# A change to a kernel

A Trainium2 kernel in raw Bass. Each change is traced through the code before it is run; then its result is given, and at the end why.

## The inputs

From the reference program:

~~~python
D_MODEL = 1024
BATCH = 1
SEQ = 512
DEPTH = 1
N_Q_HEADS = 8
N_KV_HEADS = 2
GROUP = N_Q_HEADS // N_KV_HEADS
HEAD_DIM = 64
ROT_DIM = HEAD_DIM // 4
ROPE_THETA = 500000.0
WINDOW = 128
ATTN_BLOCK = 128
ATTN_WIDTH = N_Q_HEADS * HEAD_DIM
KV_WIDTH = N_KV_HEADS * HEAD_DIM
HGRN_HEADS = 4
HGRN_KEY_DIM = 128
HGRN_VAL_DIM = 128
HGRN_KEY_WIDTH = HGRN_HEADS * HGRN_KEY_DIM
HGRN_WIDTH = HGRN_HEADS * HGRN_VAL_DIM
HGRN_CHUNK = 64
IN_SIZES = (ATTN_WIDTH, KV_WIDTH, KV_WIDTH,
            HGRN_KEY_WIDTH, HGRN_KEY_WIDTH, HGRN_WIDTH, HGRN_WIDTH,
            D_MODEL, D_MODEL)
IN_WIDTH = sum(IN_SIZES)
N_GROUPS = 4
EXPERTS_PER_GROUP = 8
N_EXPERTS = N_GROUPS * EXPERTS_PER_GROUP
TOP_K = 2
EXPERT_FF = 512
MOE_BLOCK = 128
NORM_EPS = 1e-6
CHUNK = 64
N_LEFT_CHUNKS = 8
BAND = (N_LEFT_CHUNKS + 1) * CHUNK
D_MIX = D_MODEL
D_ATTN = D_MIX // 2
N_HEADS = D_ATTN // HEAD_DIM
D_POOL = D_MIX - D_ATTN
POOL_WINDOWS = (2, 4, 8, 16)
N_POOL_GROUPS = len(POOL_WINDOWS)
def setup_inputs(seed=0):
    out = dict(first_inputs(seed))
    for name, value in second_inputs(seed + 1).items():
        if name != "x":
            out[name + "_2"] = value
    return out
def setup_inputs(seed=0):
    import zlib
    import numpy as np
    out = dict(_drawn_inputs(seed))
    spreads = {}
    factors = {'q_norm_w': 4.597,
     'k_norm_w': 7.335,
     'attn_sinks': 63.709,
     'hgrn_norm_w': 2.784,
     'b_router_group': 3.224,
     'q_norm_2': 7.971,
     'k_norm_2': 7.968}
    for name, (base, spread) in spreads.items():
        noise = np.random.default_rng([zlib.crc32(name.encode()), seed]).standard_normal(out[name].shape)
        drawn = base * np.exp(spread * noise) if base else spread * noise
        out[name] = __import__('jax').numpy.asarray(drawn.astype(out[name].dtype))
    for name, factor in factors.items():
        out[name] = (out[name] * factor).astype(out[name].dtype)
    return out
~~~

## The kernel

This version passes the check below. Parts that the changes do not touch are left out, as marked.

~~~python
from contextlib import ExitStack
import concourse.bass as bass
from concourse import mybir
ALU = mybir.AluOpType
ACT = mybir.ActivationFunctionType
AX = mybir.AxisListType
F32 = mybir.dt.float32
F32R = mybir.dt.float32r
I32 = mybir.dt.int32
U32 = mybir.dt.uint32
T, D, NB = 512, 1024, 4
EPS = 1e-6
# ... lines 13 to 29 left out
    def __init__(self, sem, by=1):
        self.sem, self.by, self.n, self.at, self.known = sem, by, 0, {}, False
# ... lines 32 to 34 left out
        assert self.known or key not in self.at, key
# ... lines 36 to 39 left out
class Port:
    def __init__(self, e):
        self.e, self.past = e, {}
    def wait_ge(self, sig, key):
        v = sig.value(key)
        if self.past.get(id(sig), 0) < v:
            self.past[id(sig)] = v
            self.e.wait_ge(sig.sem, v)
# ... lines 48 to 53 left out
class Banks:
# ... lines 55 to 57 left out
        self.lo, self.hi = 0, 8
    def span(self, lo, hi):
        self.lo, self.hi, self.at = lo, hi, lo
    def take(self, n=1):
        for _ in range(16):
            b = self.at
            if b % n == 0 and b + n <= self.hi and not any(self.held[b:b + n]):
                break
            self.at = self.at + 1 if self.at + 1 < self.hi else self.lo
        else:
            raise ValueError("no bank is free")
        self.at = b + n if b + n < self.hi else self.lo
        return self.hold(b, n)
# ... lines 71 to 75 left out
    def give(self, b, n=1):
        for i in range(n):
            self.held[b + i] = False
class Unit:
    def __init__(self, key, src, kc, n):
        self.key, self.src, self.kc, self.n = key, src, kc, n
# ... lines 82 to 84 left out
class Feed:
    def __init__(self, steps, units, first, ahead):
        self.steps, self.units, self.first, self.nh = steps, units, first, ahead
        self.split = self.taken = 0
# ... lines 89 to 96 left out
    def split_to(self, j):
        while self.split < min(j, len(self.units)):
            self.split_hi()
            self.split_lo()
# ... lines 101 to 111 left out
    def take(self, key):
        u = self.taken
        assert self.units[u].key == key, (self.units[u].key, key)
        self.split_to(u + (1 if self.spread else self.nh))
        self.taken += 1
        return self.first + u
# ... lines 118 to 171 left out
def make_plan(I):
    p1 = []
# ... lines 174 to 203 left out
def dense_steps(S, feed, key, nu, nbk, order=None):
    for ui in range(nu):
# ... lines 206 to 213 left out
def dense(*a):
    for _ in dense_steps(*a):
        pass
def staged(S, feed, key, order, ahead):
    for ui, i in order:
# ... lines 219 to 232 left out
def first_rows(S, feed):
    def split(u):
# ... lines 235 to 241 left out
    feed.split = 1
# ... lines 243 to 245 left out
    staged(S, feed, ("qa",), [(0, 0), (1, 0), (0, 1), (1, 1), (0, 2), (1, 2), (0, 3), (1, 3)],
           {(1, 0): turn_steps("n1", 1, 6) + [n2], (0, 1): [n3], (1, 1): turn_steps("n1", 2, 4), (0, 2): turn_steps("n1", 3, 6), (1, 2): [("split", 3)],
            (0, 3): [("split", 4)]})
def schedule_mixer1(S, p1):
    feed = Feed(S, p1, 0, 2)
    banks = Banks()
# ... lines 252 to 254 left out
    dense(S, feed, ("kv",), 2, 4)
    banks.span(4, 8)
    def attention():
# ... lines 258 to 264 left out
        for j in range(4):
            b = banks.take()
            S.append(("at_qT", j, b))
            banks.give(b)
        for j in range(2):
            b = banks.take()
            S.append(("at_kT", j, b))
            banks.give(b)
        yield 1
        for it in range(10):
            if it == 6:
                for h in (0, 1):
                    assert ("ev", ("fh",), h) in S
# ... lines 278 to 284 left out
            if it < 8:
                b = banks.take(2)
                S.append(("at_scores", it, b))
                banks.give(b, 2)
                yield 1
            if 0 <= it - 1 < 8:
                for kb in range(2 if (it - 1) // 2 else 1):
                    b = banks.take()
                    S.append(("at_turn", it - 1, kb, b))
                    banks.give(b)
            if it >= 2:
                b = banks.take()
                S.append(("at_values", it - 2, b))
                banks.give(b)
            if it == 8:
                for h in range(4):
                    S.append(("hg_log", h))
            yield 1
    def tail(h):
        S.append(("hg_tail1", h))
# ... lines 305 to 308 left out
        b = banks.take()
        S.append(("hg_tail3", h, b))
        banks.give(b)
        yield 1
        bs = banks.take()
        S.append(("hg_sums", h, bs))
        bo = banks.take()
        for c in range(4):
            S.append(("hg_state", h, c, bo, bs))
# ... lines 318 to 323 stand in the diff
        S.append(("hg_sum", h))
# ... lines 325 to 342 stand in the diff
        assert ("ev", ("gh",), 3) in S
        yield 1
        for h in range(4):
            S.append(("hg_k", h))
        S.append(("hg_zero",))
        todo = [(h, lv) for h in range(4) for lv in range(8)]
        tails, held = [], {}
        for i in range(len(todo) + 4):
            if 0 <= i - 2 < len(todo) and todo[i - 2][1] < 7:
                S.append(("hg_scaled", *todo[i - 2]))
            if i < len(todo) and todo[i][1] < 7:
                S.append(("hg_decay", *todo[i]))
            if 0 <= i - 3 < len(todo):
                held[i - 3] = banks.take()
                S.append(("hg_products", *todo[i - 3], held[i - 3]))
            if i >= 4:
                S.append(("hg_place", *todo[i - 4], held[i - 4]))
                banks.give(held[i - 4])
                if todo[i - 4][1] == 7:
                    tails.append(tail(todo[i - 4][0]))
            for q in list(tails):
                next(q, None)
            if i == 8:
                S.append(("at_high",))
# ... lines 367 to 370 left out
            yield from q
    def branch_a():
        S.append(("z_load", 0))
        u = feed.take(("ba", 0))
        for i in range(4):
# ... lines 376 to 399 stand in the diff
    for i in range(NB):
        at = S.index(("ev", ("wo", 0), i)) + 1
        S.insert(at, ("hn_half", i))
    dense(S, feed, ("wo", 1), 2, 4)
    assert feed.taken == len(p1)
# ... lines 405 to 410 left out
    for i in range(NB):
        at = S.index(("ev", ("wo", 1), i)) + 1
        S[at:at] = follow[i]
def schedule_moe(S, loop):
    banks = Banks()
    def one(*step):
        b = banks.take()
        S.append((*step, b))
        banks.give(b)
    if loop:
        S.append(("choose", 0))
    def product(kind, i):
        b = banks.take()
# ... lines 424 to 427 left out
        banks.give(b)
        return b
    def first_gate():
        b = banks.take()
# ... lines 432 to 435 left out
        banks.give(b)
# ... lines 437 to 441 left out
    def down(i):
        b = banks.take(2)
        S.append(("down", i, b))
        banks.give(b, 2)
# ... lines 446 to 467 left out
def schedule_opening(S, feed, tail):
    n = tail.index(next(q for q in tail if q[:3] == ("combine", NP - 1, 0)))
    home = {(0, 0): 4, (0, 1): 5, (1, 0): 0, (1, 1): 1, (2, 0): 6, (2, 1): 7, (3, 0): 2, (3, 1): 3}
    u, key = feed.first, ("ffn1", "g", 0, 0)
# ... lines 472 to 487 left out
    feed.split = 2
    return n
def first_gate_ffn(S, feed, pre, order):
    key = (pre, "g", 0, 0)
# ... lines 492 to 494 left out
        for ui, i in [(1, a), (1, b)] + rest:
# ... lines 496 to 498 left out
                S.extend([("ev", key, a), ("ev", key, b)] + turn_steps(pre, d, 4))
# ... lines 500 to 504 left out
        feed.taken = 2
    else:
        staged(S, feed, key, [(0, a), (0, b), (1, a), (1, b)] + rest,
               {(0, b): turn_steps(pre, c, 4), (1, a): turn_steps(pre, d, 6), (1, c): [("split", 3)]})
# ... lines 509 to 579 left out
def schedule_mixer2(S, feed, p4, first4, next_feed):
    banks = Banks()
# ... lines 582 to 589 left out
    feed.spread = True
# ... lines 591 to 696 left out
    next_feed.split = 2
def program(nc, I, out):
# ... lines 699 to 701 left out
    KB = 1024
# ... lines 703 to 711 left out
    with ctx:
        sigs = []
        def sig(name, by=1):
            s = Sig(ctx.enter_context(nc.semaphore(name)), by)
            sigs.append(s)
            return s
        PS = ctx.enter_context(nc.psum_tensor("PS", [128, 8, 512], F32))
        raw = [nc.alloc_sbuf_tensor_at(f"raw{i}", [128, 2048], F32, offset=ring + i * 8 * KB) for i in range(4)]
        hi = [nc.alloc_sbuf_tensor_at(f"hi{i}", [128, 2048], F32R, offset=ring + (4 + i) * 8 * KB) for i in range(2)]
        lo = [nc.alloc_sbuf_tensor_at(f"lo{i}", [128, 2048], F32R, offset=ring + (6 + i) * 8 * KB) for i in range(2)]
# ... lines 722 to 727 left out
        zsp = nc.dram_tensor("zsp", [16, 128, 512], F32)
        x_sb = at("x_sb", 0, [128, NB, D])
        C1 = at("C1", 16, [128, NC1])
        SM = at("SM", 19.25, [128, 184])
# ... lines 732 to 736 left out
        ident, ones = cst("ident"), cst("ones")
# ... lines 738 to 748 left out
        ssa, msa, warm = SM[:, 164:168], SM[:, 168:172], SM[:, 172:173]
# ... lines 750 to 787 left out
        hss = at("hss", 31.5, [128, 16])
# ... lines 789 to 792 left out
        zw = [[at(f"zw{c}{w}", o[w], [128, 4, 512]) for w in range(2)] for c, o in enumerate(((40, 56), (112, 120)))]
        zr = [[zw[c][q % 2][:, q // 2, :] for q in range(8)] for c in range(2)]
# ... lines 795 to 811 left out
        SG, HF, HT = (at(n, 124 + 2 * i, [128, 4, 128]) for i, n in enumerate(("SG", "HF", "HT")))
        ro = [0]
        def rt(n):
            o = ro[0]
            ro[0] += n
            assert ro[0] <= 1600
# ... lines 818 to 828 left out
        xs_f2 = [at(f"xs{tb}_ffn2", o, [128, D]) for tb, o in enumerate((104, 88, 84, 80))]
# ... lines 830 to 837 left out
        A11, A2l, S1, S2, S3, S4 = ([at(f"{n}{w}", o, [128, 4, 256], F32R) for w, o in zip("hl", os)] for n, os in (
# ... lines 839 to 846 left out
        qn, kn, v2 = (at(n, 80 + 8 * i, [128, NB, 512]) for i, n in enumerate(("qn2", "kn2", "v2")))
# ... lines 848 to 850 left out
        P2 = [[at(f"P2{i}{k}", o, [128, 4, 128]) for k, o in enumerate(os)]
              for i, os in enumerate(((136.5, 138.5, 140.5, 24), (26, 28, 30, 92.25)))]
# ... lines 853 to 858 left out
        a2h, a2l = at("a2h", 64, [128, 4, T], F32R), at("a2l", 72, [128, 4, T], F32R)
        W0 = [at(f"PP{i}", 80 + 2.0625 * i, [128, 16 + T]) for i in range(2)]
        dd = [at(f"dd{i}", 84.25 + 2 * i, [128, T]) for i in range(4)]
        ot = at("ot", 32, [128, NB, D])
        d_ident, d_first, d_const, d_late, d_out = (sig("d_" + n, 16) for n in ("ident", "first", "const", "late", "out"))
# ... lines 864 to 870 stand in the diff
        a_hi, v_lo = sig("a_rounded"), sig("v_rest")
        p_mm, a_ev, v_ev = sig("p_product"), sig("a_evicted"), sig("v_evicted")
        p_at, a_at, v_at = sig("p_attn"), sig("a_attn"), sig("v_attn")
        p_hg, a_hg, v_hg, g_hg = sig("p_hgrn"), sig("a_hgrn"), sig("v_hgrn"), sig("g_hgrn")
        p_rt, a_rt, v_rt, g_rt = sig("p_route"), sig("a_route"), sig("v_route"), sig("g_route")
        a_sum, v_sum, v_made = sig("a_sum"), sig("v_sum"), sig("v_made")
        p_m2, a_m2, v_m2, g_m2 = sig("p_mix2"), sig("a_mix2"), sig("v_mix2"), sig("g_mix2")
        class Moe:
            def __init__(self, n, loop):
                self.loop = loop
                self.w = [sig(f"{n}d_w{i}", 16) for i in range(12)] if loop else d_w
                self.p, self.a, self.v = sig(n + "p_moe"), sig(n + "a_moe"), sig(n + "v_moe")
        p1, p2, p3, p4, p5, l3, l5 = make_plan(I)
        U = p1 + p2 + p3 + p4 + p5
        first_moe, first3 = len(p1), len(p1) + len(p2)
# ... lines 886 to 890 left out
        for j, q in enumerate(U):
# ... lines 892 to 903 left out
        def place_ffn(first, n, loads, at_raw, at_hl):
            held = []
            for j, q in enumerate(loads):
# ... lines 907 to 912 left out
            for j in range(n):
                u = U[first + j]
                u.hi, u.lo = hi[j % 2], lo[j % 2]
                u.hl_free = at_hl[j] if j < 2 else [U[first + j - 2].done]
                if u.src is None:
                    b = blocks(u.key[0], u.key[2])
                    u.raw = {"T2": XW, "T4": U[b[1]].raw, "T1": U[b[0]].raw}[u.made]
        def raw_ends(loads):
            return [raw_done([q for q in loads if q.raw is raw[r]][-1]) for r in range(4)]
        def place(first, n, raws, his, los, at_raw, at_hl):
            for j in range(n):
                u = U[first + j]
                r, h = j % len(raws), j % len(his)
                u.raw, u.hi, u.lo = raws[r], his[h], los[h]
                u.raw_free = at_raw[r] if j < len(raws) else split_events(first + j - len(raws))
                u.hl_free = at_hl[h] if j < len(his) else [U[first + j - len(his)].done]
        for group, first, n in ((p1, 0, len(p1)), (p2, first_moe, len(p2)), (p3, first3, len(p3)), (p5, first5, len(p5))):
            for j in range(n):
                key = group[j].key
                ui = sum(1 for q in group[:j] if q.key == key)
                if group is not p2:
# ... lines 934 to 937 left out
                    group[j].done = (p_mm, (key, ui, 0 if key[0] == "ffn2" and key[1] in "gu" and key[2:] == (0, 0) else nbk - 1))
# ... lines 939 to 970 left out
        before, experts, experts_again, after = [], [], [], []
# ... lines 972 to 1002 left out
        def normed_rows(port, name, tb, k):
            if tb is None:
                tb = NORMS[name][3][3]
            port.wait_ge(a_norm, (name, "h", tb, k // 4))
            port.wait_ge(v_norm, (name, "l", tb, k // 4))
        def operand(key):
            n = key[0]
            if n in ("ba", "bh"):
                xh, xl = (aTh, aTl) if n == "ba" else (hTh, hTl)
                def ready(port, k, i):
                    port.wait_ge(a_hg, ("aT" if n == "ba" else "hTh", k))
                    port.wait_ge(v_hg, ("aTl" if n == "ba" else "hTl", k))
# ... lines 1015 to 1045 left out
        def sp_program(sp):
# ... lines 1047 to 1049 left out
            def load(u, w):
                q = U[u]
                dst = q.raw[:, 0:q.kc * q.n].rearrange("p (k n) -> p k n", k=q.kc)
# ... lines 1053 to 1087 left out
            sp.wait_ge(d_z[0], 14)
            sp.wait_ge(d_z[1], 15)
        def sp_again(sp):
            e = sp.e
            for j, q in enumerate(p2):
                u = first_moe + j
                if j >= 12:
                    sp.wait_ge(again.p, p2[earlier_unit(j)].key)
                dst = q.raw[:, 0:q.kc * q.n].rearrange("p (k n) -> p k n", k=q.kc)
                e.dma_start(dst, q.src).then_inc(*again.w[q.slot](u))
# ... lines 1098 to 1112 stand in the diff
                e.dma_start(WR[:, :, :], I["w_router"]).then_inc(*d_r(1))
                e.dma_start(BR[:, :], I["b_router"].partition_broadcast(128)[:, 0, :]).then_inc(*d_r(2))
            todo = {"z_load": z_load, "r_load": r_load}
            for name, *a in before + experts:
                if name in todo:
# ... lines 1118 to 1126 left out
            for w, name in enumerate(("q_norm_2", "k_norm_2")):
# ... lines 1128 to 1147 left out
        def pe_moe(pe, m, freed, todo):
# ... lines 1149 to 1176 left out
            def gu(kind, i, h, b):
# ... lines 1178 to 1181 left out
                for kk in range(4):
# ... lines 1183 to 1220 left out
        def pe_program(pe):
# ... lines 1222 to 1244 left out
            def seven(n, p, pr, t, u):
                q = U[u]
                b = 4 + t if pr in (1, 5, 6) else 6 + t
                h, l = (x[:, 0:2048].rearrange("p (k n) -> p k n", k=4) for x in (q.hi, q.lo))
# ... lines 1249 to 1256 left out
                for k in range(4):
                    left_ready(pe, n, p, pr, k, t)
                    g = pr in (2, 3, 4, 6)
                    e.matmul(PS[:, b, :], xh[:, k, c], h[:, k, :], start=k == 0 and not g, stop=False, skip_group_check=g)
                    e.matmul(PS[:, b, :], xh[:, k, c], l[:, k, :], start=False, stop=False, skip_group_check=g)
# ... lines 1262 to 1279 stand in the diff
                    if kk == q.kc // 2 and u in halved:
                        pe.wait_ge(a_hi, u)
                        pe.wait_ge(v_lo, u)
                    c = slice(i * 128, i * 128 + 128)
                    if still:
                        e.matmul(o, xh[:, k, c], h[:, kk, :], start=s0, stop=False)
                        e.matmul(o, xh[:, k, c], l[:, kk, :], start=False, stop=False)
                        x = e.matmul(o, xl[:, k, c], h[:, kk, :], start=False, stop=s1)
                    else:
# ... lines 1289 to 1295 stand in the diff
            def at_qT(j, b):
                pe.wait_ge(v_at, "x2")
                taken(b)
                for i in range(NB):
                    x = e.transpose(PS[:, b, i * 128:i * 128 + 128], qkn[:, i, 2 * j:2 * j + 2, :].rearrange("p h d -> p (h d)"),
# ... lines 1301 to 1344 left out
            def hg_products(h, lv, b):
                taken(b)
                if lv == 7:
                    pe.wait_ge(v_ev, (("qh",), h))
                    pe.wait_ge(a_hg, ("k", h))
# ... lines 1350 to 1365 left out
            def hg_sums(h, b):
                pe.wait_ge(a_ev, (("ih",), 3))
                pe.wait_ge(a_hg, ("KN", h))
# ... lines 1369 to 1386 left out
            def hg_turn(h, b):
# ... lines 1388 to 1511 left out
        def act_moe(act, m, todo):
            e = act.e
            def cols(g, c, b):
# ... lines 1515 to 1518 left out
                e.activation(XG[g % 2][:, c, :], PS[:, b, :], ACT.Copy, scale=n2p[:, c:c + 1]).then_inc(*m.a(("XG", g, c)))
# ... lines 1520 to 1529 left out
            def down(i, b):
# ... lines 1531 to 1534 left out
                for h in range(2):
                    e.activation(YH[:, h, :], PS[:, b + h, :], ACT.Copy, scale=ws[:, i % 8:i % 8 + 1]).then_inc(*m.a(("YH", i, h)))
            todo.update({"cols": cols, "hidden": hidden, "turn_h": turn_h, "down": down})
        def act_program(act):
            e = act.e
            def rounded(u, part=None):
# ... lines 1541 to 1549 left out
                e.copy(q.hi[:, a:b], q.raw[:, a:b]).then_inc(*a_hi((u, 0) if part == 0 else u))
            def half(name, tb):
                x_ready(act, name, tb, 0)
                e.activation(NORMS[name][0][tb][:, 0:512], x_sb[:, tb, 0:512], ACT.Square,
                             accum_out=ssa[:, tb:tb + 1]).then_inc(*a_norm((name, "sqa", tb)))
            def normed(name, tb):
                c = slice(tb, tb + 1)
                x_ready(act, name, tb, 1)
                e.activation(NORMS[name][0][tb][:, 512:1024], x_sb[:, tb, 512:1024], ACT.Square,
                             accum_out=ss4[:, c]).then_inc(*a_norm((name, "sq", tb)))
                act.wait_ge(v_norm, (name, "ms", tb))
                e.activation(sd4[:, c], ms4[:, c], ACT.Sqrt).then_inc(*a_norm((name, "sd", tb)))
            rooted = normed
            def turned(name, tb, b):
                th = NORMS[name][1]
                for h in range(2):
# ... lines 1566 to 1568 left out
                    e.copy(th[:, 4 * h:4 * h + 4, tb * 128:tb * 128 + 128],
                           PS[:, b + h, :].rearrange("p (k t) -> p k t", k=4)).then_inc(*a_norm((name, "h", tb, h)))
# ... lines 1571 to 1582 left out
            def table():
                e.activation(warm, ones[:, 0:1], ACT.Sqrt).then_inc(*a_norm("table"))
            def norm(name, tb):
                c = slice(tb, tb + 1)
                x_ready(act, name, tb, 0)
                e.activation(NORMS[name][0][tb], x_sb[:, tb, :], ACT.Square, accum_out=ss4[:, c]).then_inc(*a_norm((name, "sq", tb)))
                act.wait_ge(v_norm, (name, "ms", tb))
                e.activation(sd4[:, c], ms4[:, c], ACT.Sqrt).then_inc(*a_norm((name, "sd", tb)))
            def warm_up():
                act.wait_ge(v_norm, "warm")
                e.activation(warm, warm, ACT.Sqrt).then_inc(*a_norm("warm"))
# ... lines 1594 to 1598 left out
            def bounds():
                act.wait_ge(v_at, "le0")
                e.activation(le0, le0, ACT.Exp).then_inc(*a_at("le0"))
                act.wait_ge(v_at, "le1")
                e.activation(le1, le1, ACT.Exp).then_inc(*a_at("le1"))
            zs = [0]
            def ev(key, i):
                n = key[0]
                if n in by_scalar or n in by_both or (n in ("ffn1", "ffn2") and key[1] == "g") or (n == "in2" and key[1] != 0):
                    act.wait_ge(p_mm, (key, 1, i))
# ... lines 1609 to 1613 left out
                elif n == "qh":
                    e.activation(qh[:, i, :], o, ACT.Tanh, scale=0.5).then_inc(*a_ev(done))
                elif n == "fh":
                    e.activation(bb[:, i, :], o, ACT.Tanh, scale=0.5).then_inc(*a_ev(done))
                elif n == "ih":
                    e.copy(vh[:, i, :], o).then_inc(*a_ev(done))
                elif n == "gh":
                    act.wait_ge(a_at, "cos")
                    e.activation(gs[:, i, :], o, ACT.Tanh, scale=0.5).then_inc(*a_ev(done))
                elif n in ZS:
                    c = zs[0]
                    zs[0] += 1
                    if c >= 2:
                        act.wait_ge(d_z[c % 2], c - 2)
                    e.copy(stg[c % 2][:, :], o).then_inc(*a_ev(done))
                    act.wait_ge(a_ev, done)
                    e.dma_start(zsp[c, :, :], stg[c % 2][:, :]).then_inc(*d_z[c % 2](c))
                elif n == "bh":
                    c = key[1]
                    act.wait_ge(v_ev, ("m", c, i))
                    e.activation(mTh[:, 4 * c + i, :], zr[c][2 * i], ACT.Copy, scale=0.5).then_inc(*a_ev(("mT", 4 * c + i)))
                elif n in ("ffn1", "ffn2"):
# ... lines 1636 to 1647 left out
                    elif key[1] == "u" and key[2:] != (0, 0):
                        _, _, p, cut = key
                        act.wait_ge(v_ev, (key, i))
                        if p and cut == 0:
                            act.wait_ge(p_mm, ((n, "s", p - 1), 6, 1))
# ... lines 1653 to 1665 left out
            def at_square():
# ... lines 1667 to 1673 left out
                e.activation(QS[:, :], QS[:, :], ACT.Sqrt).then_inc(*a_at("sd"))
# ... lines 1675 to 1680 left out
            def at_scores(it, b):
# ... lines 1682 to 1685 left out
                for q in range(4):
                    e.activation(s[:, q, :], s[:, q, :], ACT.Exp, bias=c[:, 12 + q:13 + q],
                                 accum_out=c[:, 8 + q:9 + q]).then_inc(*a_at(("exp", it, q)))
                e.activation(c[:, 4:8], c[:, 4:8], ACT.Exp).then_inc(*a_at(("es", it)))
            def at_turn(it, kb, b):
                act.wait_ge(p_at, ("tr", it, kb))
                if it >= 2:
                    act.wait_ge(p_at, ("val", it - 2))
                e.copy(pTb[it % 2][:, kb, :, :].rearrange("p h q -> p (h q)"), PS[:, b, :]).then_inc(*a_at(("pT", it, kb)))
            def at_values(it, b):
                n, j = it // 2, it % 2
# ... lines 1697 to 1708 stand in the diff
                act.wait_ge(p_at, ("kT", 1))
                e.activation(cum[:, h, :], bb[:, h, :], ACT.Ln, bias=lb[:, h:h + 1]).then_inc(*a_hg(("ln", h)))
            def hg_k(h):
                act.wait_ge(p_at, ("val", 7))
                e.activation(kh[:, h, :], bb[:, h, :], ACT.Identity, scale=-1.0, bias=oml[:, h:h + 1]).then_inc(*a_hg(("k", h)))
            def hg_decay(h, lv):
                e_ = E[(7 * h + lv) % 4]
                act.wait_ge(v_hg, ("d", h, lv))
                e.activation(e_[:, :], e_[:, :], ACT.Exp).then_inc(*a_hg(("dec", h, lv)))
            def hg_tail1(h):
# ... lines 1719 to 1723 left out
                e.activation(QB[:, :], b3, ACT.Exp).then_inc(*a_hg(("QB", h)))
                act.wait_ge(v_hg, ("TK", h))
                e.activation(TK[:, :], TK[:, :], ACT.Exp, scale=-1.0).then_inc(*a_hg(("TK", h)))
                e.activation(eb[:, :], bv[:, :, 127], ACT.Exp).then_inc(*a_hg(("eb", h)))
            def at_high():
                act.wait_ge(a_at, ("o", 7))
                act.wait_ge(p_at, ("val", 7))
                for c in range(4):
                    e.copy(aTh[:, c, :], attnT[:, c, :]).then_inc(*a_hg(("aT", c)))
            def hg_tail3(h, b):
# ... lines 1734 to 1736 left out
                e.copy(KN[:, :, :].rearrange("p c k -> p (c k)"), PS[:, b, 0:384]).then_inc(*a_hg(("KN", h)))
            def hg_out(h, bo):
                act.wait_ge(v_hg, ("ho", h))
                act.wait_ge(p_hg, ("KT", h))
                e.activation(TK[:, :], ho[:, h, :, :].rearrange("p c v -> p (c v)"), ACT.Square).then_inc(*a_hg(("sq", h)))
# ... lines 1742 to 1750 stand in the diff
            def hn_half(tb):
                act.wait_ge(v_ev, (("wo", 0), tb))
                e.activation(sqd[:, tb, :], x_sb[:, tb, 0:512], ACT.Square, accum_out=sh4[:, tb:tb + 1]).then_inc(*a_norm(("hn", "half", tb)))
            def norm_hn(tb):
                act.wait_ge(v_ev, (("wo", 1), tb))
                e.activation(sqd[:, 4 + tb, :], x_sb[:, tb, 512:1024], ACT.Square, accum_out=ss4[:, tb:tb + 1]).then_inc(*a_norm(("hn", "sq", tb)))
                act.wait_ge(v_norm, ("hn", "ms", tb))
                e.activation(sd4[:, tb:tb + 1], ms4[:, tb:tb + 1], ACT.Sqrt).then_inc(*a_norm(("hn", "sd", tb)))
# ... lines 1759 to 1762 left out
            def hn_high(tb):
                act.wait_ge(v_norm, ("hn", "rs", tb))
                e.activation(hnh[:, tb, :].rearrange("t (k p) -> t k p", k=8), x_sb[:, tb, :].rearrange("t (p k) -> t k p", k=8),
                             ACT.Copy, scale=rs4[:, tb:tb + 1]).then_inc(*a_rt(("hnh", tb)))
            def route():
                act.wait_ge(v_rt, "dlg")
                e.activation(dlg, dlg, ACT.Exp).then_inc(*a_rt("dlg"))
                act.wait_ge(v_rt, "e2")
# ... lines 1771 to 1777 stand in the diff
            todo.update({"hi": rounded, "half": half, "normed": normed, "rooted": rooted, "table": table})
            def act_steps(steps):
                for name, *a in steps:
                    if name in todo:
                        todo[name](*a)
            act_steps(before + experts)
            yield act_steps, {}
            def m2_norm(w):
# ... lines 1786 to 1792 left out
                e.activation(qs, qs, ACT.Sqrt).then_inc(*a_m2(("sd", w)))
            def m2_T(w, j, b):
                act.wait_ge(p_m2, ("T", w, j))
                act.wait_ge(d_b, "pool")
                e.activation((q2T, k2T)[w][:, j, :], PS[:, b, :], ACT.Copy, scale=qkw[:, w:w + 1]).then_inc(*a_m2(("T", w, j)))
            def m2_scores(n):
# ... lines 1799 to 1802 left out
                for q in range(4):
                    e.activation(s[:, q, :], s[:, q, :], ACT.Exp, bias=c[:, 4 + q:5 + q],
# ... lines 1805 to 1810 left out
            def m2_values(n, b):
# ... lines 1812 to 1814 left out
                act.wait_ge(p_mm, (("in2", 2), 1, 3))
                e.copy(a2h[:, 2 * j:2 * j + 2, q], PS[:, b, 0:256].rearrange("p (c q) -> p c q", c=2)).then_inc(*a_m2(("ah", n)))
            def m2_pooled(gi, b):
                act.wait_ge(p_m2, ("pool", gi))
                act.wait_ge(p_mm, (("in2", 2), 1, 3))
                e.activation(pTh[:, gi, :], PS[:, b, :], ACT.Copy, scale=psc[:, gi:gi + 1]).then_inc(*a_m2(("pTh", gi)))
            todo = {"sum": sum_hi, "sum_hi": sum_hi, "half": half, "normed": normed, "turned": turned, "turn_hidden": turn_hidden, "ev": ev, "m2_norm": m2_norm, "m2_T": m2_T, "m2_scores": m2_scores,
                    "m2_turn": m2_turn, "m2_values": m2_values, "m2_pooled": m2_pooled, "hi": todo["hi"]}
# ... lines 1823 to 1882 left out
        def dve_program(dve):
            e = dve.e
            def rest(u, part=None):
# ... lines 1886 to 1892 left out
                e.tensor_tensor(q.lo[:, a:b], q.raw[:, a:b], q.hi[:, a:b].bitcast(F32), ALU.subtract).then_inc(*v_lo(key))
            def half(name, tb):
                dve.wait_ge(a_norm, (name, "sqa", tb))
                e.tensor_scalar(msa[:, tb:tb + 1], ssa[:, tb:tb + 1], 1.0 / D, EPS, ALU.mult, ALU.add).then_inc(*v_norm((name, "msa", tb)))
            def rooted(name, tb):
                c = slice(tb, tb + 1)
                dve.wait_ge(a_norm, (name, "sq", tb))
# ... lines 1900 to 1902 left out
                dve.wait_ge(a_norm, (name, "sd", tb))
                e.reciprocal(rs4[:, c], sd4[:, c]).then_inc(*v_norm((name, "rs", tb)))
            def scaled(name, tb):
                c = slice(tb, tb + 1)
                dve.wait_ge(v_norm, (name, "rs", tb))
# ... lines 1908 to 1920 left out
            def turned(name, tb, b):
                _, th, tl, _ = NORMS[name]
                k, t = (slice(0, 4), slice(4, 8)), slice(tb * 128, tb * 128 + 128)
                for h in range(2):
                    dve.wait_ge(a_norm, (name, "h", tb, h))
# ... lines 1926 to 1939 left out
            def sum_(n, p, w):
                if w == "S3":
                    first_rows_ready(n, p)
                    if p:
                        dve.wait_ge(p_mm, ((n, "s", p - 1), 6, 1))
# ... lines 1945 to 1981 left out
            def seven_x(n, p, pr, t):
                r, c = QUARTER[pr]
                v = x_sb[:, 2 * r + t, c * 512:c * 512 + 512]
                dve.wait_ge(p_mm, ((n, "s", p), pr, t))
# ... lines 1986 to 1989 left out
            def norm(name, tb):
                c = slice(tb, tb + 1)
                dve.wait_ge(a_norm, (name, "sq", tb))
                e.tensor_scalar(ms4[:, c], ss4[:, c], 1.0 / D, EPS, ALU.mult, ALU.add).then_inc(*v_norm((name, "ms", tb)))
                dve.wait_ge(a_norm, (name, "sd", tb))
                e.reciprocal(rs4[:, c], sd4[:, c]).then_inc(*v_norm((name, "rs", tb)))
                dve.wait_ge(v_norm, (name, "rs", tb))
# ... lines 1997 to 1999 left out
            def warm_up():
                e.memset(warm, 1.0).then_inc(*v_norm("warm"))
# ... lines 2002 to 2027 left out
            def bounds():
# ... lines 2029 to 2037 left out
                e.reciprocal(lsum, lsum).then_inc(*v_at("lrec"))
# ... lines 2039 to 2046 left out
            def ev(key, i):
# ... lines 2048 to 2054 left out
                elif n == "qa":
                    dve.wait_ge(p_mm, (key, 1, i))
                    e.tensor_copy(qkn[:, i, 0:8, :].rearrange("p h d -> p (h d)"), o).then_inc(*v_ev(done))
                elif n == "ba":
                    c = key[1]
                    z = zr[c][2 * i]
                    dve.wait_ge(p_mm, (key, 0, i))
                    dve.wait_ge(a_ev, ("z", c, 2 * i))
                    e.scalar_tensor_tensor(out=z, in0=z, scalar=1.0, in1=o, op0=ALU.add, op1=ALU.mult).then_inc(*v_ev(done))
                elif n == "bh":
                    c = key[1]
                    z0, z1 = zr[c][2 * i], zr[c][2 * i + 1]
                    dve.wait_ge(p_mm, (key, 0, i))
# ... lines 2068 to 2070 left out
                    dve.wait_ge(v_ev, (("ba", c), i))
# ... lines 2072 to 2075 left out
                elif n == "wo":
                    v = x_sb[:, i, key[1] * 512:key[1] * 512 + 512]
                    dve.wait_ge(p_mm, (key, 1, i))
                    e.tensor_tensor(v, v, o, ALU.add).then_inc(*v_ev(done))
                elif n in ("ffn1", "ffn2") and key[1] == "u":
                    _, _, p, cut = key
                    dve.wait_ge(p_mm, (key, 1, i))
# ... lines 2083 to 2111 left out
                elif n in ("ffn1", "ffn2") and key[1] == "d":
                    v = x_sb[:, i, key[3] * 512:key[3] * 512 + 512]
                    dve.wait_ge(p_mm, (key, 1, i))
                    dve.wait_ge(v_sum, ("x", n, NS - 1, {(0, 0): 1, (0, 1): 6, (1, 0): 4, (1, 1): 5}[i // 2, key[3]], i % 2))
                    e.scalar_tensor_tensor(out=v, in0=o, scalar=0.5, in1=v, op0=ALU.mult, op1=ALU.add).then_inc(*v_ev(done))
                elif n == "in2" and key[1] == 0:
                    dve.wait_ge(p_mm, (key, 1, i))
                    e.tensor_copy(qn[:, i, :], o).then_inc(*v_ev(done))
            def at_square():
# ... lines 2121 to 2126 left out
                dve.wait_ge(a_at, "sd")
                e.reciprocal(QS[:, :], QS[:, :]).then_inc(*v_at("rq"))
# ... lines 2129 to 2171 left out
            def at_weights(it):
# ... lines 2173 to 2178 left out
                e.reciprocal(c[:, 16:20], c[:, 8:12]).then_inc(*v_at(("rl", it)))
# ... lines 2180 to 2190 left out
            def hg_scan(h):
                dve.wait_ge(a_hg, ("ln", h))
                e.tensor_tensor_scan(cum[:, h, :], M1[:, 256:768], cum[:, h, :], 0.0, ALU.mult, ALU.add).then_inc(*v_hg(("scan", h)))
            def hg_decay(h, lv):
# ... lines 2195 to 2199 left out
                dve.wait_ge(a_hg, ("k", 3))
# ... lines 2201 to 2206 left out
            def hg_scaled(h, lv):
# ... lines 2208 to 2211 left out
                dve.wait_ge(a_hg, ("dec", h, lv))
                dve.wait_ge(a_hg, ("k", h))
# ... lines 2214 to 2227 left out
            def hg_tail1(h):
                bv = cum[:, h, :].rearrange("p (n w) -> p n w", w=128)
                if h:
                    dve.wait_ge(v_hg, ("hs", h - 1))
# ... lines 2232 to 2235 left out
            def hg_tail2(h):
                dve.wait_ge(a_hg, ("QB", h))
                e.tensor_tensor(QB[:, :], QB[:, :], qh[:, h, :], ALU.mult).then_inc(*v_hg(("QB", h)))
                dve.wait_ge(a_hg, ("TK", h))
                e.tensor_tensor(TK[:, :], TK[:, :], kh[:, h, :], ALU.mult).then_inc(*v_hg(("TKk", h)))
            def at_low(c):
                dve.wait_ge(a_hg, ("aT", c))
                e.tensor_tensor(aTl[:, c, :], attnT[:, c, :], aTh[:, c, :].bitcast(F32), ALU.subtract).then_inc(*v_hg(("aTl", c)))
            def hg_state(h, c, bo, b):
# ... lines 2245 to 2251 left out
                else:
                    dve.wait_ge(p_hg, ("o", h, c))
                    dve.wait_ge(a_hg, ("eb", h))
# ... lines 2255 to 2260 left out
            def hg_sum(h):
                hs = hss[:, 4 * h:4 * h + 4]
                dve.wait_ge(a_hg, ("sq", h))
                e.tensor_reduce(hs, TK[:, :].rearrange("p (c v) -> p c v", c=4), AX.X, ALU.add).then_inc(*v_hg(("hs", h)))
            def hg_var(a, b):
                hs = hss[:, 4 * a:4 * b]
                dve.wait_ge(v_hg, ("hs", b - 1))
# ... lines 2268 to 2274 stand in the diff
            def hg_turn(h, b):
                dve.wait_ge(a_hg, ("hTh", h))
                e.scalar_tensor_tensor(out=hTl[:, h, :], in0=PS[:, b, :], scalar=hnw, in1=hTh[:, h, :].bitcast(F32), op0=ALU.mult,
                                       op1=ALU.subtract).then_inc(*v_hg(("hTl", h)))
            def norm_hn(tb):
                c = slice(tb, tb + 1)
                if tb == 0:
                    dve.wait_ge(a_norm, ("hn", "half", 3))
                    e.tensor_scalar(sh4, sh4, D * EPS, None, ALU.add).then_inc(*v_norm(("hn", "half")))
                    dve.wait_ge(v_norm, ("hn", "half"))
                dve.wait_ge(a_norm, ("hn", "sq", tb))
                e.tensor_scalar(ms4[:, c], ss4[:, c], sh4[:, c], 1.0 / D, ALU.add, ALU.mult).then_inc(*v_norm(("hn", "ms", tb)))
                dve.wait_ge(a_norm, ("hn", "sd", tb))
                e.reciprocal(rs4[:, c], sd4[:, c]).then_inc(*v_norm(("hn", "rs", tb)))
# ... lines 2289 to 2299 left out
            def logits(tb):
                dve.wait_ge(p_rt, ("lg", tb))
                dve.wait_ge(v_norm, ("hn", "rs", tb))
# ... lines 2303 to 2305 left out
            def make_ones():
                dve.wait_ge(d_const, 5)
                e.tensor_copy(OU[:, 0:128], ones).then_inc(*v_rt(("ou", 0)))
# ... lines 2309 to 2323 left out
            def route():
# ... lines 2325 to 2338 left out
                for k, o in enumerate((o1, o2)):
# ... lines 2340 to 2357 left out
                e.reciprocal(gsum, gsum).then_inc(*v_rt("pg"))
# ... lines 2359 to 2362 left out
                e.reciprocal(den, den).then_inc(*v_rt("rden"))
# ... lines 2364 to 2392 left out
            def m2_norm(w):
# ... lines 2394 to 2400 left out
                dve.wait_ge(a_m2, ("sd", w))
                e.reciprocal(qs, qs).then_inc(*v_m2(("rq", w)))
# ... lines 2403 to 2456 left out
            def m2_weights(n):
# ... lines 2458 to 2461 left out
                e.reciprocal(c[:, 12:16], c[:, 8:12]).then_inc(*v_m2(("rl", n)))
# ... lines 2463 to 2587 left out
def kernel(**inputs):
# ... lines 2589 to 2614 left out
    I = {n: nc.dram_tensor("in_" + n, a.shape, mybir.dt.from_np(a.dtype), kind="ExternalInput").ap()
# ... lines 2616 to 2620 left out
~~~

## The check

Each version is built for the chip and then run in the instruction-level simulator with its race detector on. The run must end, and the outputs must be finite and agree with the reference within bounds. A version can fail by a data race, a semaphore race, a deadlock, NaN or inf, wrong values, a read of memory that it has not written, or a refusal by the build. The simulator fills memory that was never written with NaN and refuses most reads of bytes that still belong to an earlier tile.

## Change 1, to the kernel above

~~~diff
--- before.py
+++ after.py
@@ -318,6 +318,8 @@
             if c == 2:
                 banks.give(bs)
             yield 1
+        if h == 3:
+            S.extend([("z_sig", 0, 0), ("ev", ("ba", 0), 0), ("ev", ("ba", 0), 1), ("hg_table",)])
         S.append(("hg_out", h, bo))
         banks.give(bo)
         yield 1
@@ -325,18 +327,27 @@
         yield 1
         if h < 2:
             return
-        heads = (0, 1, 2) if h == 2 else (3,)
-        S.append(("hg_var", heads[0], heads[-1] + 1))
-        yield 1
-        for q in heads:
-            S.append(("hg_scale", q))
+        if h == 2:
+            S.append(("hg_var", 0, 3))
             yield 1
-            if h == 2:
-                yield 1
-            b = banks.take()
-            S.append(("hg_turn", q, b))
-            banks.give(b)
-        yield 1
+            for q in range(3):
+                S.append(("hg_scale", q))
+                yield 2
+                b = banks.take()
+                S.append(("hg_turn", q, b))
+                banks.give(b)
+            yield 1
+            return
+        assert ("mm", ("ba", 0), 0, 3, u_bh - 1) in S and feed.first + feed.split == u_bh + 1
+        u = feed.take(("bh", 0))
+        assert u == u_bh
+        S.extend([("hi", u + 1, 0), ("hg_var", 3, 4), ("hi", u + 1, 1)])
+        S.extend(("mm", ("bh", 0), 0, i, u, 0, 3) for i in range(2))
+        S.extend([("hg_scale", 3), ("ev", ("ba", 0), 2), ("ev", ("ba", 0), 3), ("lo", u + 1, 0)])
+        S.append(("hg_turn", 3, banks.take()))
+        S.extend([("lo", u + 1, 1), ("z_load", 1), ("r_load",), ("z_sig", 0, 1)])
+        S.extend(("mm", ("bh", 0), 0, i, u, 0, 3) for i in range(2, 4))
+        feed.split += 1
     def hgrn():
         for h in range(4):
             S.append(("hg_scan", h))
@@ -376,24 +387,22 @@
             S.append(("mm", ("ba", 0), 0, i, u))
             feed.ahead(i)
             yield 1
+    u_bh = feed.first + next(j for j, q in enumerate(p1) if q.key == ("bh", 0))
     main = [dense_steps(S, feed, (n,), 2, 4) for n, _, _ in INP[2:]] + [branch_a()]
     feed.spread = True
     interleave(main, chain(attention(), hgrn()))
     feed.spread = False
-    S.append(("z_sig", 0))
+    S.extend(("mm", ("bh", 0), 0, i, u_bh, 3, 4) for i in range(4))
+    u = u_bh + 2
+    S.extend([("ev", ("bh", 0), 0), ("hi", u, 0), ("ev", ("bh", 0), 1), ("hi", u, 1), ("ev", ("bh", 0), 2), ("z_sig", 1, 0), ("ev", ("bh", 0), 3),
+              ("z_sig", 1, 1)])
+    feed.split += 1
+    u = feed.take(("ba", 1))
     for i in range(4):
-        S.append(("ev", ("ba", 0), i))
-    S.append(("r_load",))
-    S.append(("z_load", 1))
-    u = feed.take(("bh", 0))
-    for i in range(4):
-        S.append(("mm", ("bh", 0), 0, i, u))
-        if i == 3:
-            feed.split_to(feed.taken + 2)
-        S.append(("ev", ("bh", 0), i))
-        if i == 1:
-            S.append(("z_sig", 1))
-    dense(S, feed, ("ba", 1), 1, 4)
+        S.append(("mm", ("ba", 1), 0, i, u))
+        S.append(("ev", ("ba", 1), i))
+        if i < 2:
+            S.append(("lo", u + 1, i))
     dense(S, feed, ("bh", 1), 1, 4)
     S.append(("ones",))
     dense(S, feed, ("wo", 0), 2, 4)
@@ -864,7 +873,7 @@
         d_x = [sig(f"d_x{i}", 16) for i in range(NB)]
         d_w = [sig(f"d_w{i}", 16) for i in range(12)]
         d_z = [sig(f"d_z{i}", 16) for i in range(2)]
-        d_zr = [sig(f"d_zr{i}", 16) for i in range(2)]
+        d_zr = [sig(f"d_zr{i}", 16) for i in range(4)]
         d_row = {n: sig("d_row_" + n, 16) for n in ("n1", "ffn1", "n2", "ffn2")}
         d_r, d_b, d_bt = sig("d_router", 16), sig("d_small", 16), sig("d_bias", 16)
         p_norm, a_norm, v_norm = sig("p_turned"), sig("a_norm"), sig("v_norm")
@@ -1098,15 +1107,14 @@
         def pool_program(pool):
             e = pool.e
             def z_load(c):
-                pool.wait_ge(d_z[0], 14)
-                pool.wait_ge(d_z[1], 15)
+                pool.wait_ge(d_z[0], (10, 14)[c])
+                pool.wait_ge(d_z[1], (11, 15)[c])
                 if c == 0:
                     pool.wait_ge(p_mm, (("zb1",), 1, 3))
                 else:
                     pool.wait_ge(v_hg, ("hTl", 3))
-                    pool.wait_ge(a_ev, ("z", 0, 7))
                 for w in range(2):
-                    e.dma_start(zw[c][w][:, :, :], zsp[8 * w + 4 * c:8 * w + 4 * c + 4, :, :].rearrange("i p n -> p i n")).then_inc(*d_zr[w](c))
+                    e.dma_start(zw[c][w][:, :, :], zsp[8 * w + 4 * c:8 * w + 4 * c + 4, :, :].rearrange("i p n -> p i n")).then_inc(*d_zr[2 * c + w](c))
             def r_load():
                 pool.wait_ge(v_hg, ("hTl", 3))
                 e.dma_start(n2p[:, :], I["norm2_w"].rearrange("o (p k) -> p (o k)", k=8)).then_inc(*d_r(0))
@@ -1262,18 +1270,19 @@
                     x = e.matmul(PS[:, b, :], xl[:, k, c], h[:, k, :], start=False, stop=k == 3, skip_group_check=g)
                 x.then_inc(*p_mm(((n, "s", p), pr, t)))
                 freed[b] = [(v_sum, ("x", n, p, pr, t))]
-            def mm(key, ui, i, u):
+            def mm(key, ui, i, u, a=0, b=None):
                 q = U[u]
                 xh, xl, still, ready = operand(key)
                 first = (u, 0) if u in halved else u
                 pe.wait_ge(a_hi, first)
                 pe.wait_ge(v_lo, first)
-                if ui == 0:
+                b = q.kc if b is None else b
+                if ui == 0 and a == 0:
                     taken(i)
                 h, l = (x[:, 0:q.kc * q.n].rearrange("p (k n) -> p k n", k=q.kc) for x in (q.hi, q.lo))
                 o = PS[:, i, 0:q.n if still else 512]
                 k0 = 4 * ui
-                for kk in range(q.kc):
+                for kk in range(a, b):
                     k = k0 + kk
                     s0, s1 = k == 0, q.last and kk == q.kc - 1
                     ready(pe, k, i)
@@ -1289,7 +1298,8 @@
                         e.matmul(o, h[:, kk, c], xh[:, k, :], start=s0, stop=False)
                         e.matmul(o, h[:, kk, c], xl[:, k, :], start=False, stop=False)
                         x = e.matmul(o, l[:, kk, c], xh[:, k, :], start=False, stop=s1)
-                x.then_inc(*p_mm((key, ui, i)))
+                if b == q.kc:
+                    x.then_inc(*p_mm((key, ui, i)))
             def ev(key, i):
                 scalar = key[0] in by_scalar or (key[0] in ("ffn1", "ffn2") and key[1] == "g") or (key[0] == "in2" and key[1] != 0)
                 freed[i] = [(a_ev if scalar else v_ev, (key, i))]
@@ -1697,12 +1707,13 @@
                 act.wait_ge(p_at, ("val", it))
                 e.copy(attnT[:, 2 * j:2 * j + 2, n * 128:n * 128 + 128],
                        PS[:, b, 0:256].rearrange("p (c q) -> p c q", c=2)).then_inc(*a_at(("o", it)))
-            def z_sig(c):
-                for w in range(2):
-                    act.wait_ge(d_zr[w], c)
-                    for i in range(4):
-                        q = 2 * i + w
-                        e.activation(zr[c][q], zr[c][q], ACT.Tanh, scale=0.5).then_inc(*a_ev(("z", c, q)))
+            def z_sig(c, w):
+                act.wait_ge(d_zr[2 * c + w], c)
+                for i in range(4):
+                    q = 2 * i + w
+                    e.activation(zr[c][q], zr[c][q], ACT.Tanh, scale=0.5).then_inc(*a_ev(("z", c, q)))
+            def hg_table():
+                e.activation(warm, ones[:, 0:1], ACT.Sqrt).then_inc(*a_norm("hg_table"))
             def hg_log(h):
                 act.wait_ge(v_hg, ("fg", h))
                 act.wait_ge(p_at, ("qT", 3))
@@ -1742,9 +1753,7 @@
             def hg_var(a, b):
                 hs = hss[:, 4 * a:4 * b]
                 act.wait_ge(v_hg, ("ms", a))
-                e.activation(hs, hs, ACT.Ln).then_inc(*a_hg(("hl", a)))
-                act.wait_ge(a_hg, ("hl", a))
-                e.activation(hs, hs, ACT.Exp, scale=-0.5).then_inc(*a_hg(("he", a)))
+                e.activation(hs, hs, ACT.Sqrt).then_inc(*a_hg(("sd", a)))
             def hg_turn(h, b):
                 act.wait_ge(p_hg, ("hT", h))
                 e.activation(hTh[:, h, :], PS[:, b, :], ACT.Copy, scale=hnw).then_inc(*a_hg(("hTh", h)))
@@ -1771,7 +1780,7 @@
                 e.activation(e2, e2, ACT.Exp).then_inc(*a_rt("e2"))
             todo = {"warm": warm_up, "norm": norm, "turned": turned, "rope": rope, "bounds": bounds, "ev": ev, "at_square": at_square, "at_qT": at_qT,
                     "at_kT": at_kT, "at_scores": at_scores, "at_turn": at_turn, "at_values": at_values,
-                    "hg_log": hg_log, "hg_k": hg_k, "z_sig": z_sig, "hg_decay": hg_decay, "hg_tail1": hg_tail1, "at_high": at_high,
+                    "hg_log": hg_log, "hg_k": hg_k, "z_sig": z_sig, "hg_table": hg_table, "hg_decay": hg_decay, "hg_tail1": hg_tail1, "at_high": at_high,
                     "hg_tail3": hg_tail3, "hg_out": hg_out, "hg_var": hg_var, "hg_turn": hg_turn, "hn": norm_hn,
                     "hn_turn": hn_turn, "hn_half": hn_half, "hnh": hn_high, "route": route}
             act_moe(act, main, todo)
@@ -2268,7 +2277,11 @@
                 e.tensor_scalar(hs, hs, 1.0 / 128, 4 * EPS, ALU.mult, ALU.add).then_inc(*v_hg(("ms", a)))
             def hg_scale(h):
                 dve.wait_ge(v_ev, (("gh",), 3))
-                dve.wait_ge(a_hg, ("he", 3 if h == 3 else 0))
+                if h in (0, 3):
+                    hs = hss[:, 4 * h:4 * h + (12 if h == 0 else 4)]
+                    dve.wait_ge(a_hg, ("sd", h))
+                    e.reciprocal(hs, hs).then_inc(*v_hg(("rs", h)))
+                dve.wait_ge(v_hg, ("rs", 3 if h == 3 else 0))
                 for c in range(4):
                     e.scalar_tensor_tensor(out=ho[:, h, c, :], in0=ho[:, h, c, :], scalar=hss[:, 4 * h + c:4 * h + c + 1],
                                            in1=gs[:, c, h * 128:h * 128 + 128], op0=ALU.mult, op1=ALU.mult).then_inc(*v_hg(("hn", h, c)))
~~~

### Trace

1. Hunks in order.
- tail(3) gains `z_sig 0,0`, two `ba` evictions and `hg_table` before `hg_out`.
- tail(2) keeps heads 0 to 2. tail(3) gains an inlined `bh` start: PSUM banks 0 to 3, ring unit `u_bh + 1`, and `hg_turn 3` on a held bank.
- The main sequence after `interleave` is rewritten.
- `d_zr` grows from 2 to 4 semaphores.
- `z_load` waits for 10/11 or 14/15, drops `("z", 0, 7)`, and indexes `d_zr[2 * c + w]`.
- `mm` takes a k range `a, b` and increments only at the end.
- ACT `z_sig(c, w)`, new `hg_table`, and `hg_var` with one Sqrt. DVE `hg_scale` adds a reciprocal over `hss`.

2. Order of the tails. Could PE reach the new `bh` products before `hg_turn 2`, whose output they need? `todo` has 32 entries, so i runs 0 to 35. Tail 2 is appended at i = 27 and tail 3 at i = 35. Tail 3 gets one `next`, which emits `hg_tail1` and `hg_tail2`. The rest comes through the visible `yield from q`, whose loop header is left out. Taken in list order, tail 2 ends first. In the first pass `ready(pe, k, i)` with k = 0, 1, 2 then needs only heads 0, 1, 2, all earlier in S. Head 3 is needed only by the `3, 4` pass, after `hg_turn 3`. No cycle appears.

3. The builder assertion. `feed.first + feed.split == u_bh + 1` needs `bh` 0 split and nothing further. `branch_a` takes `ba` 0 and calls `feed.ahead(i)` after each product, i = 3 included, with no yield between. With spread on, `take` asks for `split_to(u + 1)`, so `feed.take(("bh", 0))` adds no split. Whether main is exhausted by then depends on `interleave`, which is left out; tail 3 is the last piece of the other chain.

4. Feed count. Call `bh` 0 unit B. Split stands at B+1, the tail's `+= 1` makes B+2, and the one after interleave makes B+3. `feed.take(("ba", 1))` has index B+1 and asks for B+3, so nothing is split twice. Hi and lo of B+1 are emitted in the tail. Hi of B+2 is in the `bh` eviction list, and its lo is `("lo", u + 1, i)` with u = B+1. `dense(... ("bh", 1) ...)` takes B+2 and splits on to B+4, the first `wo` unit among them. Every unit has both parts before its product.

5. Ring reuse. Unit B+1 shares hi/lo with B-1, whose `done` is `(p_mm, (("ba",0),0,3))`, asserted to be in S already. Unit B+2 shares with B, whose `done` key is `(("bh",0),0,3)`. It is incremented by the `3, 4` pass for i = 3, which stands before `("hi", u, 0)` in S. That pass needs `hTh 3` and `hTl 3`, emitted earlier, so ACT waiting there is not a loop.

6. Split accumulation, banks 0 to 3. First pass i = 0: `a == 0` gives `taken(0)`, which waits for `v_ev (("ba",0),0)`. k = 0 starts, k = 1 and 2 add, and `s1` is false. There is no increment since `b` is 3. Second pass: kk = 3, `s0` false, stop if `q.last`, increment because `b == q.kc`. For i = 2 the taking waits for `ev ba 2`, placed just before `lo`. Does anything clear the bits in between? The Trainium skill's PSUM page says `first_mm` clears only its own bank and written quadrants. `hg_turn 3` takes from `span(4, 8)`, so the partial sums survive. Part 1 of a halved unit is waited for at kk = 2, inside the first pass, with kc 4.

7. `banks.take()` for `hg_turn 3` is never given back. Does a later taker run out? `take` skips held banks, so one of four is lost. No later taker is printed, and lines 405 to 410 are left out; a pair still fits beside one held bank in either pair. An unreleased bank creates no hazard by itself.

8. z staging. c = 0 reads `zsp[0:4]` and `zsp[8:12]`. Increments for c = 10 and 11 are waited for. ACT issues store c only after `d_z[c % 2]` shows c - 2, so each semaphore has one DMA in flight and count 10 covers 0, 2, 4, 6, 8, 10. Stores 12 to 15 touch other rows. c = 1 reads rows 4 to 7 and 12 to 15, with waits 14 and 15. Destination `zw[0]` at 40 and 56 KiB still waits for the last `zb1` product. If `stg` lay there, stores 12 to 15 would now collide; its address is left out.

9. The dropped wait on `("z", 0, 7)`. It kept c = 1's DMA off semaphores that ACT had yet to wait on for c = 0. Now `d_zr[0]`, `[1]` serve c = 0 and `[2]`, `[3]` serve c = 1, with the key made and waited on as the same c. Did it also guard 112 to 128 KiB, where SG and HF lie? `v_hg ("hTl", 3)` follows `a_hg ("hTh", 3)`, hence ACT's earlier work (a strict FIFO queue), the PE transposes and `hg_sum 3` on DVE. z_sig(0, 1) touches only `zw[0]`. `r_load` keeps its own wait and now follows stronger ones.

10. z consumers. `ev ba` 0 and 1 read `zr[0][0]` and `zr[0][2]`; z_sig(0, 0) makes q = 0, 2, 4, 6. `ev bh` needs odd q, made by z_sig(0, 1) earlier in S. Chunk 1: z_sig(1, 0) and (1, 1) precede `ev ba 1`. `d_zr` for c = 1 comes from a Pool step before them. DVE at `ev ba 0` waits for ACT's z_sig, which waits only for the DMA; PE then waits for DVE. No ring of waits.

11. `hg_var` and `hg_scale`. DVE makes `ms`, ACT waits for `("ms", a)` and increments `("sd", a)` with a = 0 or 3. DVE waits for `("sd", 0)`, inverts `hss[:, 0:12]`, increments `("rs", 0)` and waits for it before using the scalar, which the vector page's stale-scalar warning demands. Heads 1 and 2 wait for `rs 0`. Head 3 takes `hss[:, 12:16]` under its own keys. Reciprocal of Sqrt equals the former Exp(-0.5 Ln), and the `4 * EPS` term is unchanged.

12. `hg_table` writes `warm` from `ones[:, 0:1]`, as `table` does. Nothing printed reads `warm` as a result. `ones` is in C1; DVE's `make_ones` waits for `d_const 5`. ACT at this point stands behind many DVE and PE products, though the wait that covers `ones` is in left-out lines. The accesses are legal for ScalarE.

13. Weighing. Every printed wait has an earlier producer in S, the split count closes, and the new semaphores remove the sharing that the old wait protected. Riskiest is the partial `bh` accumulation held open across head 3's turn, closed by `if ui == 0 and a == 0: taken(i)` together with `s0 = k == 0`. Residual doubt lies with the `stg` address, the load that covers `ones`, and the assertion under `interleave`. The forecast is that the version passes.

Verdict before the run: it passes the check (chance of passing: 80 in 100).

### Result

The version passed the check. It also gave the right result on a Trainium2 chip.

## Why change 1 passed

A near version failed with a semaphore race:

~~~text
SemaphoreRace: Pool (I-6251) increments semaphore 124:d_zr1 from 16 to 32 and is not ordered after Activation (I-1679)'s wait for it >= 16, which can be met by Pool (I-6246) (incremented it to 16) and also by this update: on hardware the wait may pass after either.
~~~

From that version to this one:

~~~diff
--- before.py
+++ after.py
@@ -874,5 +874,5 @@
         d_w = [sig(f"d_w{i}", 16) for i in range(12)]
         d_z = [sig(f"d_z{i}", 16) for i in range(2)]
-        d_zr = [sig(f"d_zr{i}", 16) for i in range(2)]
+        d_zr = [sig(f"d_zr{i}", 16) for i in range(4)]
         d_row = {n: sig("d_row_" + n, 16) for n in ("n1", "ffn1", "n2", "ffn2")}
         d_r, d_b, d_bt = sig("d_router", 16), sig("d_small", 16), sig("d_bias", 16)
@@ -1115,5 +1115,5 @@
                     pool.wait_ge(v_hg, ("hTl", 3))
                 for w in range(2):
-                    e.dma_start(zw[c][w][:, :, :], zsp[8 * w + 4 * c:8 * w + 4 * c + 4, :, :].rearrange("i p n -> p i n")).then_inc(*d_zr[w](c))
+                    e.dma_start(zw[c][w][:, :, :], zsp[8 * w + 4 * c:8 * w + 4 * c + 4, :, :].rearrange("i p n -> p i n")).then_inc(*d_zr[2 * c + w](c))
             def r_load():
                 pool.wait_ge(v_hg, ("hTl", 3))
@@ -1709,5 +1709,5 @@
                        PS[:, b, 0:256].rearrange("p (c q) -> p c q", c=2)).then_inc(*a_at(("o", it)))
             def z_sig(c, w):
-                act.wait_ge(d_zr[w], c)
+                act.wait_ge(d_zr[2 * c + w], c)
                 for i in range(4):
                     q = 2 * i + w
~~~

The risky place is the second pair of z loads. `z_load` 1 now stands in S before `("z_sig", 0, 1)`, and the diff drops `pool.wait_ge(a_ev, ("z", 0, 7))`. Pool then issues the c = 1 DMAs after `v_hg ("hTl", 3)`, and for w = 1 nothing makes ACT pass its c = 0 wait, or the c = 0 DMA complete, first.

The line that holds is `.then_inc(*d_zr[2 * c + w](c))` over four semaphores, matched by `act.wait_ge(d_zr[2 * c + w], c)`. Each semaphore gets one DMA and one wait value.

The near version used `d_zr[w]` over two semaphores. Its message names `d_zr1`: Pool's rise from 16 to 32 is not ordered after Activation's wait for 16, so either DMA can meet it. `d_zr0` was safe by order: `("z_sig", 0, 0)` comes before `hg_out` 3, hence before `hTh` 3 and `hTl` 3.

In the kernel before the change, `z_sig` 0 preceded `z_load` 1, and the wait for `("z", 0, 7)` came after both c = 0 waits. The rule is stated by the message and by the Trainium skill's DMA page, which asks for one semaphore per in-flight slot because a later DMA's early increments can fill the count. The near version on a chip: not run.

The trace in hindsight. Step 9 decided it: the dropped wait "kept c = 1's DMA off semaphores that ACT had yet to wait on", and four semaphores replace it. Step 8 rightly closes the early wait for 10 and 11: ACT waits for store c - 2 before store c, so one DMA is in flight per `d_z`. Step 13 ranks the partial `bh` sums as riskiest; the near run broke at the `d_zr` semaphores instead. Steps 2, 3, 7, 8 and 12 rest partly on left-out lines: the loop before `yield from q`, `interleave`, lines 405 to 410, the address of `stg`, and the wait that covers `ones`. The passing run settles these for this build.

To carry over. When a change moves a DMA ahead of the wait for an earlier DMA, or drops the wait that kept them apart, check whether both increment one semaphore. If nothing orders the second increment after that wait or after the increments it counts, either can meet the wait; a semaphore for each, as here, cures it.
